# A change to a kernel

A Trainium2 kernel in raw Bass. Each change is traced through the code before it is run; then its result is given, and at the end why.

## The inputs

From the reference program:

~~~python
D_MODEL = 1024
BATCH = 1
SEQ = 1024
DEPTH = 1
MLA_HEADS = 8
QK_NOPE_DIM = 128
QK_ROPE_DIM = 64
V_HEAD_DIM = 128
Q_LORA_RANK = 384
KV_LORA_RANK = 256
MLA_WIDTH = MLA_HEADS * V_HEAD_DIM
QK_HEAD_DIM = QK_NOPE_DIM + QK_ROPE_DIM
ROPE_THETA = 10000.0
ATTN_BLOCK = 128
SSM_HEAD_DIM = 64
SSM_HEADS = 16
SSM_WIDTH = SSM_HEADS * SSM_HEAD_DIM
SSM_GROUPS = 2
SSM_STATE = 128
CONV_WIDTH = 4
CHUNK = 128
CONV_CH = SSM_WIDTH + 2 * SSM_GROUPS * SSM_STATE
MIX_WIDTH = MLA_WIDTH + SSM_WIDTH
IN_SPLITS = (Q_LORA_RANK, KV_LORA_RANK + QK_ROPE_DIM, MLA_WIDTH, CONV_CH, SSM_HEADS, SSM_WIDTH)
IN_WIDTH = sum(IN_SPLITS)
DEEPNORM_ALPHA = (2.0 * DEPTH) ** 0.25
DEEPNORM_BETA = (8.0 * DEPTH) ** -0.25
RMS_EPS = 1e-6
LN_EPS = 1e-5
kernel_name = "hybrid_mla_ssd_parallel_heads_deepnorm_adaln"
_drawn_inputs = setup_inputs
def setup_inputs(seed: int = 0) -> dict:
    key = jax.random.key(seed)
    ks = jax.random.split(key, 20)
    f32 = jnp.float32
    n = lambda k, shape, s: jax.random.normal(k, shape, f32) * s
    L = DEPTH
    dt0 = jnp.exp(jax.random.uniform(ks[12], (L, SSM_HEADS), f32, math.log(1e-3), math.log(1e-1)))
    return {
        "x": jax.random.normal(ks[0], (BATCH, SEQ, D_MODEL), f32),
        "c": jax.random.normal(ks[1], (BATCH, D_MODEL), f32),
        "positions": jnp.broadcast_to(jnp.arange(SEQ, dtype=jnp.int32), (BATCH, SEQ)),
        "w_ada": n(ks[2], (L, D_MODEL, 3 * D_MODEL), 0.5 * D_MODEL ** -0.5),
        "b_ada": n(ks[3], (L, 3 * D_MODEL), 0.02),
        "w_in": n(ks[4], (L, D_MODEL, IN_WIDTH), D_MODEL ** -0.5),
        "q_norm_g": 1.0 + n(ks[5], (L, Q_LORA_RANK), 0.05),
        "w_qb": n(ks[6], (L, Q_LORA_RANK, MLA_HEADS * QK_HEAD_DIM), Q_LORA_RANK ** -0.5),
        "kv_norm_g": 1.0 + n(ks[7], (L, KV_LORA_RANK), 0.05),
        "w_kvb": n(ks[8], (L, KV_LORA_RANK, MLA_HEADS * (QK_NOPE_DIM + V_HEAD_DIM)), KV_LORA_RANK ** -0.5),
        "conv_w": n(ks[9], (L, CONV_WIDTH, CONV_CH), CONV_WIDTH ** -0.5),
        "conv_b": n(ks[10], (L, CONV_CH), 0.02),
        "dt_bias": dt0 + jnp.log(-jnp.expm1(-dt0)),
        "a_log": jnp.log(jax.random.uniform(ks[13], (L, SSM_HEADS), f32, 1.0, 16.0)),
        "d_skip": 1.0 + n(ks[14], (L, SSM_HEADS), 0.1),
        "ssm_norm_g": 1.0 + n(ks[15], (L, SSM_WIDTH), 0.05),
        "w_out": n(ks[16], (L, MIX_WIDTH, D_MODEL), DEEPNORM_BETA * MIX_WIDTH ** -0.5),
        "ln_g": 1.0 + n(ks[17], (L, D_MODEL), 0.05),
        "ln_b": n(ks[18], (L, D_MODEL), 0.02),
    }
def setup_inputs(seed=0):
    import zlib
    import numpy as np
    out = dict(_drawn_inputs(seed))
    spreads = {}
    factors = {'b_ada': 5.685,
     'q_norm_g': 8.0,
     'w_qb': 4.023,
     'kv_norm_g': 8.0,
     'conv_b': 8.0,
     'd_skip': 5.303,
     'ssm_norm_g': 6.446,
     'ln_b': 2.909}
    for name, (base, spread) in spreads.items():
        noise = np.random.default_rng([zlib.crc32(name.encode()), seed]).standard_normal(out[name].shape)
        drawn = base * np.exp(spread * noise) if base else spread * noise
        out[name] = __import__('jax').numpy.asarray(drawn.astype(out[name].dtype))
    for name, factor in factors.items():
        out[name] = (out[name] * factor).astype(out[name].dtype)
    return out
~~~

## The kernel

This version passes the check below. Parts that the changes do not touch are left out, as marked.

~~~python
from contextlib import ExitStack
import numpy as np
import concourse.bass as bass
from concourse import mybir
F32 = mybir.dt.float32
F32R = mybir.dt.float32r
I32 = mybir.dt.int32
ALU = mybir.AluOpType
ACT = mybir.ActivationFunctionType
AX = mybir.AxisListType
P = 128
D = 1024
S = 1024
KT = D // P
HB = 512
NHALF = S // HB
HEADS = 8
ROPE = 64
# ... lines 19 to 26 left out
CHUNKS = S // P
# ... lines 28 to 36 left out
RMS_EPS = 1e-6
LN_EPS = 1e-5
SCALE = 192.0 ** -0.5
NEG = -1.0e30
MAGIC = 12582912.0
PI2_A = 6.28125
PI2_B = 0.0019350051879882812
PI2_C = float(2 * np.pi - 6.28125 - 0.0019350051879882812)
RT = 4
# ... lines 46 to 51 stand in the diff
    scy = nc.dram_tensor("ssm_scratch", [NST, P, S], F32).ap()
    scg = nc.dram_tensor("ssm_gated_scratch", [NST, P, S], F32).ap()
    sco = nc.dram_tensor("attn_scratch", [HEADS, P, S], F32).ap()
    ctx = ExitStack()
    with ctx:
        def at(offset, spec):
            made = []
            for name, shape, dt in spec:
                made.append(nc.alloc_sbuf_tensor_at(name, shape, dt, offset=offset))
                offset += -(-int(np.prod(shape[1:])) * 4 // 32) * 32
            return made, offset
# ... lines 63 to 73 stand in the diff
        (cx,), e = at(reg_a, [("cx", [P, 13, S], F32)])
        assert e <= reg_b
        (qlh, qll, ckh, ckl, hwr, hwh, hwl), e = at(reg_a, [
            ("qlh", [P, QLT, S], F32R), ("qll", [P, QLT, S], F32R), ("ckh", [P, KLT, S], F32R),
            ("ckl", [P, KLT, S], F32R), ("hwr", [P, 1280], F32), ("hwh", [P, 1280], F32R), ("hwl", [P, 1280], F32R)])
# ... lines 79 to 81 left out
        (uh, ul, wraw, wh, wl, ost), b1 = at(reg_b, [
            ("uh", [P, KT, S], F32R), ("ul", [P, KT, S], F32R), ("wraw", [P, 2, KT, P], F32),
            ("wh", [P, 2, KT, P], F32R), ("wl", [P, 2, KT, P], F32R), ("ost", [P, 2, S], F32)])
        (acc, wada, uf, vrow), e = at(b1, [("acc", [P, 2, 2 * P], F32), ("wada", [P, 4, KT, 2 * P], F32),
                                           ("uf", [P, 2, S], F32), ("vrow", [NVEC, P], F32)])
        assert e <= limit
        (qk, xr, rb), e = at(b1, [("qk", [P, LAT, S], F32), ("xr", [P, 2, S + 4], F32), ("rb", [P, 2, S], F32)])
# ... lines 89 to 96 stand in the diff
        hd = [at(reg_b + i * 28 * 1024, [
            (f"qnh{i}", [P, S], F32R), (f"qnl{i}", [P, S], F32R), (f"knh{i}", [P, S], F32R),
            (f"knl{i}", [P, S], F32R), (f"qr{i}", [P, S], F32R), (f"vh{i}", [P, CHUNKS, P], F32R),
            (f"vl{i}", [P, CHUNKS, P], F32R)])[0] for i in range(2)]
        (rl, pth, ptl, prob, zs, ob), ta_at = at(reg_b + 56 * 1024, [
            ("rl", [P, 2, S], F32), ("pth", [P, CHUNKS, HB], F32R), ("ptl", [P, CHUNKS, HB], F32R),
# ... lines 103 to 117 left out
        def bk(i):
            return bank[i // 2][:, i % 2, :]
# ... lines 120 to 127 left out
        small_in = sem("small_in")
        x_in = [sem(f"x_in{k}") for k in range(KT)]
# ... lines 130 to 145 left out
        w_hi = sem("w_hi")
        w_split = sem("w_split")
        proj_ready = sem("proj_ready")
        proj_evac = sem("proj_evac")
        dt_v = sem("dt_v")
        dt_abs = sem("dt_abs")
        dt_log = sem("dt_log")
        dt_done = sem("dt_done")
# ... lines 154 to 156 left out
        ss_mm = sem("ss_mm")
        root_ready = sem("root_ready")
        lat_ready = sem("lat_ready")
        z_out = [sem("z_out0"), sem("z_out1")]
        dvec = sem("dve_chain")
# ... lines 162 to 167 stand in the diff
        acb_ready = sem("acb_ready")
        exa_ready = sem("exa_ready")
        arg_ready = sem("arg_ready")
        dec_ready = sem("dec_ready")
        g_ready = sem("g_ready")
# ... lines 173 to 241 left out
        block = ctx.enter_context(nc.Block())
        class Chain:
            def __init__(self, eng, s):
                self.eng, self.s, self.n, self.base = eng, s, 0, 0
            def link(self, ins):
                ins.then_inc(self.s, 1)
                self.n += 1
                self.eng.wait_ge(self.s, self.base + self.n)
            def loop(self, i, per):
                self.start, self.per = self.n, per
                self.base, self.n = self.start + per * i, 0
            def end(self, count):
                assert self.n == self.per, (self.n, self.per)
                self.base, self.n = 0, self.start + self.per * count
# ... lines 256 to 261 stand in the diff
        def rope_sum(eng, h):
            eng.wait_ge(qr_swapped, 32 * h + 32)
            eng.tensor_tensor(ta[:], ta[:], tb[:], ALU.add).then_inc(qr_sum, 1)
        def rope_low(eng, b, h):
            qr = hd[b][4]
            eng.wait_ge(qr_hi, h + 1)
            eng.tensor_tensor(qr[64:128, :], ta[64:128, :], qr[64:128, :].bitcast(F32),
                              ALU.subtract).then_inc(qr_ready, 1)
        w3 = w_in[0].rearrange("(k p) n -> p k n", p=P)
        @block.sync
        def _(sp):
            sp.dma_start(ccol[:], c[0].rearrange("(p t) -> p t", t=KT)).then_inc(c_in, 16)
            def vectors():
# ... lines 275 to 280 left out
                    (vrow[89:97], ssmg[0].rearrange("(t p) -> t p", p=P)),
                ):
                    sp.dma_start(dst, src).then_inc(vec_in, 16)
            def small_inputs():
# ... lines 285 to 293 stand in the diff
            for k in range(KT):
                sp.dma_start(xin[:, :, k * P:(k + 1) * P],
                             x[0, :, k * P:(k + 1) * P].rearrange("(s p) n -> p s n", p=P)).then_inc(x_in[k], 16)
                if k >= 4:
# ... lines 298 to 301 left out
                if k == 0:
                    vectors()
                    sp.dma_start(wraw[:, 0, :, 0:ROPE], w3[:, :, W_KV_ROPE:W_KV_ROPE + ROPE]).then_inc(w_in_sem[0], 16)
                    sp.dma_start(wraw[:, 0, :, ROPE:ROPE + 16], w3[:, :, W_DT:W_DT + 16]).then_inc(w_in_sem[0], 16)
                    sp.dma_start(wraw[:, 1], w3[:, :, 0:P]).then_inc(w_in_sem[1], 16)
# ... lines 307 to 310 left out
            def load_tile(p, col, wait):
                src = w3[:, :, bass.ds(address(col), P)]
                if wait is not None:
                    sp.wait_ge(w_split, wait)
                sp.dma_start(wraw[:, p], src).then_inc(w_in_sem[p], 16)
            def store_z(tile, p, i):
                dst = scr[bass.ds(address(i), 1)]
                sp.wait_ge(proj_evac, tile)
                sp.dma_start(dst, ost[:, p, :]).then_inc(z_out[p], 16)
            def store_y(i):
                col = address(i * P)
                sp.wait_ge(y_evac, 4 * i + 4)
                sp.dma_start(scy[:, :, bass.ds(col, P)].rearrange("j p l -> p j l"), xd[:]).then_inc(y_out, 16)
            for t in range(2, 6):
                load_tile(t % 2, (t - 1) * P, t - 1)
                if t == 3:
                    sp.wait_ge(xt_ready, KT)
# ... lines 328 to 364 left out
            def latent(t):
                sp.wait_ge(w_split, 33 + t if t < 2 else 34)
                if t >= 2:
                    sp.wait_ge(lat_split, t - 1)
                sp.dma_start(wraw[:, t % 2], scr[t].rearrange("p (k n) -> p k n", n=P)).then_inc(lat_in[t % 2], 16)
            sp.wait_ge(stage_ready, CHUNKS)
# ... lines 371 to 382 left out
            sp.wait_ge(y_out, 16 * CHUNKS + 16)
            sp.wait_ge(proj_ready, 68)
            sp.wait_ge(y_evac, 4 * CHUNKS)
# ... lines 386 to 390 left out
            def mixed_and_weights(n):
# ... lines 392 to 397 left out
                src = sco[kt] if kt < HEADS else scg[kt - HEADS]
                sp.dma_start(mxr[q][:], src[:, half * HB:(half + 1) * HB]).then_inc(mx_in[q], 16)
            def head_io(h, fill):
                if fill and not (isinstance(h, int) and h == HEADS - 2):
                    head_weights(h + 2, h + 2)
                z_att, z_ssm, head = address(h + Z_ATT0), address(h + Z_SSM0), address(h)
# ... lines 404 to 415 left out
                sp.dma_start(rl[:, 1, :], scy[bass.ds(head, 1)]).then_inc(y_in, 16)
# ... lines 417 to 419 left out
                sp.dma_start(scg[bass.ds(head, 1)], rl[:, 1, :]).then_inc(yg_out, 16)
                sp.wait_ge(o_ready, 2 * h + 2)
                sp.dma_start(sco[bass.ds(head, 1)], ob[:]).then_inc(o_out, 16)
# ... lines 423 to 443 left out
            for q in range(RT):
                sp.wait_ge(done[q], 16 * CHUNKS // RT)
        @block.gpsimd
        def _(pool):
            ch = Chain(pool, poolc)
            ch.link(pool.memset(ident[:], 0.0))
            pool.affine_select(ident[:], ident[:], pattern=[[-1, P]], compare_op=ALU.not_equal, fill=1.0,
                               base=0, channel_multiplier=1).then_inc(consts, 1)
            ch.link(pool.memset(mask_qk[:], 0.0))
            pool.affine_select(mask_qk[:], mask_qk[:], pattern=[[-1, P]], compare_op=ALU.is_ge, fill=NEG,
                               base=0, channel_multiplier=1).then_inc(consts, 1)
            ch.link(pool.memset(mask_ls[:], 0.0))
            pool.affine_select(mask_ls[:], mask_ls[:], pattern=[[1, P]], compare_op=ALU.is_ge, fill=NEG,
                               base=0, channel_multiplier=-1).then_inc(consts, 1)
            pool.memset(ones[:], 1.0).then_inc(consts, 1)
            def split_tile(p, tile, cols=P):
# ... lines 460 to 471 stand in the diff
            split_tile(1, 3)
            with pool.Fori(2, 9) as j:
                for p in range(2):
                    split_tile(p, 2 * j + p)
            with pool.Fori(0, CHUNKS) as i:
                split_tile(0, 2 * i + 18)
                pool.wait_ge(stage_ready, i + 1)
                pool.wait_ge(y_out, 16 * i + 16)
                pool.tensor_tensor(xd[:], stg[:, 0:NST, :], dsk[:].unsqueeze(2).to_broadcast([P, NST, P]),
                                   ALU.mult).then_inc(xd_ready, 1)
                split_tile(1, 2 * i + 19)
            def weights_low(h, part):
                r = HW_PART[part]
                pool.wait_ge(hw_hi, 2 * h + part + 1)
                pool.tensor_tensor(hwl[:, r], hwr[:, r], hwh[:, r].bitcast(F32), ALU.subtract).then_inc(hw_split, 1)
            for t in range(LAT):
# ... lines 488 to 492 left out
                pool.tensor_tensor(lo, wraw[:, t % 2].rearrange("p k n -> p (k n)"), hi.bitcast(F32),
                                   ALU.subtract).then_inc(lat_split, 1)
            def ssm_tile(h, g):
                pool.wait_ge(y_in, 16 * h + 16)
                pool.wait_ge(zy_in, 16 * h + 16)
                pool.tensor_tensor(rl[:, 1, :], rl[:, 1, :], rl[:, 0, :], ALU.mult).then_inc(yg_ready, 1)
                pool.wait_ge(yg_ready, h + 1)
                ch.link(pool.tensor_tensor(rl[:, 0, :], rl[:, 1, :], rl[:, 1, :], ALU.mult))
                pool.tensor_tensor(sqa[:, g, :], sqa[:, g, :], rl[:, 0, :], ALU.add).then_inc(sqa_ready, 1)
# ... lines 502 to 505 left out
            def fold_gate(n):
                pool.wait_ge(ow_in[n % RING], 16 * (n // RING + 1))
                pool.tensor_tensor(owr[n % RING][:], owr[n % RING][:], gate_b[:], ALU.mult).then_inc(ow_gated, 1)
# ... lines 509 to 515 left out
            pool.wait_ge(y_evac, 4 * CHUNKS)
# ... lines 517 to 537 left out
        def _(pe):
# ... lines 539 to 543 left out
            def modulation(k):
                pe.wait_ge(ada_acc, k + 1)
                for part in range(2):
                    mm = pe.matmul(bk(6)[:, 2 * k + part:2 * k + part + 1], acc[:, k % 2, part * P:(part + 1) * P],
                                   ones[:, 0:1], start=True, stop=True)
                mm.then_inc(mod_mm, 1)
# ... lines 550 to 557 left out
            def proj_mm(p, n, k, start, stop, cols=P):
                r = slice(n * HB, (n + 1) * HB)
                return three(bk(2 * p + n)[0:cols], wh[:, p, k, 0:cols], wl[:, p, k, 0:cols],
                             uh[:, k, r], ul[:, k, r], start, stop)
            x_transposes(0)
            pe.wait_ge(vec_in, 16 * 6)
            pe.transpose(bk(7)[:, 0:NVEC], vrow[:], ident[0:NVEC, 0:NVEC]).then_inc(colv_mm, 1)
            modulation(0)
            for k in range(KT):
# ... lines 567 to 569 left out
                if k == 0:
                    pe.wait_ge(w_split, 2)
                if k < KT - 2:
                    pe.wait_ge(u_split, k + 1)
                else:
# ... lines 575 to 581 stand in the diff
                pe.wait_ge(w_split, tile + 1)
                for n in range(NHALF):
                    pe.wait_ge(proj_evac, 2 * tile + n - 3)
                    for k in range(KT):
                        mm = proj_mm(p, n, k, k == 0, k == KT - 1)
                    mm.then_inc(proj_ready, 1)
# ... lines 588 to 591 left out
            pe.wait_ge(uf_ready, KT)
            for n in range(2):
                mm = pe.matmul(bk(4 + n), ones[:], cx[:, 0, n * HB:(n + 1) * HB], start=True, stop=True)
            mm.then_inc(gate_mm, 1)
# ... lines 596 to 599 left out
            for g in range(2):
                for n in range(2):
                    mm = pe.matmul(bk(4 + 2 * g + n), ones[:], rb[:, g, n * HB:(n + 1) * HB], start=True, stop=True)
            mm.then_inc(ss_mm, 1)
# ... lines 604 to 606 left out
            def proj_part(p, n, part, tile):
                if part == 0:
                    if n == 0:
                        pe.wait_ge(w_split, tile + 1)
                    pe.wait_ge(proj_evac, 2 * tile + n - 3)
                steps = [(k, q) for k in range(KT) for q in range(3)][8 * part:8 * part + 8]
                for k, q in steps:
                    a = wl if q == 2 else wh
                    b = ul if q == 1 else uh
                    mm = pe.matmul(bk(2 * p + n), a[:, p, k, :], b[:, k, n * HB:(n + 1) * HB],
                                   start=(k == 0 and q == 0), stop=(k == KT - 1 and q == 2))
                if part == 2:
# ... lines 619 to 631 stand in the diff
                if r >= 2:
                    pe.wait_ge(y_evac, 4 * c + r - 1)
                for i in range(2):
                    j = 2 * r + i
                    d = bk(6 + r % 2)[:, i * 256:(i + 1) * 256]
                    pe.matmul(d, xdt[:, j * P:(j + 1) * P], dec[:, r % 2, i * 256:(i + 1) * 256], start=True, stop=False)
                    mm = pe.matmul(d, state[:, j * P:(j + 1) * P], cts[:, r % 2, i * 256:(i + 1) * 256],
                                   start=False, stop=True)
                mm.then_inc(y_ready, 1)
            def chunk(c, fills):
# ... lines 642 to 644 left out
                    for _ in range(count):
                        p, n, part = next(parts)
                        proj_part(p, n, part, 2 * c + 18 + p)
                fill(fills[0])
                pe.wait_ge(stage_ready, c + 1)
# ... lines 650 to 656 stand in the diff
                mm.then_inc(t_ready, 1)
                fill(fills[1])
                acum_rows(0, c)
                fill(fills[2])
                acum_rows(1, c)
# ... lines 662 to 668 left out
                y_round(2, c)
                fill(fills[6])
                y_round(3, c)
                fill(fills[7])
                if isinstance(c, int) and c == CHUNKS - 1:
# ... lines 674 to 680 stand in the diff
            with pe.Fori(1, CHUNKS - 1) as c:
                chunk(c, (2, 2, 1, 2, 2, 1, 1, 1))
            chunk(CHUNKS - 1, (2, 2, 1, 2, 2, 1, 1, 1))
            pe.wait_ge(lat_split, QLT)
            pe.wait_ge(proj_evac, 68)
            wq = [t[:, 0:768].rearrange("p (k n) -> p k n", n=256) for t in (hwh, hwl)]
            wk = [t[:, 768:1280].rearrange("p (k n) -> p k n", n=256) for t in (hwh, hwl)]
            def head_proj(u, b, h):
# ... lines 689 to 699 left out
                if u < 4:
                    m0 = P * (u // 2)
                    for k in range(QLT):
                        mm = three(bk7, wq[0][:, k, m0:m0 + P], wq[1][:, k, m0:m0 + P], qlh[:, k, r], qll[:, k, r],
                                   k == 0, k == QLT - 1)
                elif u < 8:
                    m0 = P * (u // 2 - 2)
                    for k in range(KLT):
                        mm = three(bk7, wk[0][:, k, m0:m0 + P], wk[1][:, k, m0:m0 + P], ckh[:, k, r], ckl[:, k, r],
                                   k == 0, k == KLT - 1)
                else:
                    for j in range(4):
                        t = 4 * (u - 8) + j
                        mm = pe.transpose(bk7[:, j * P:(j + 1) * P], vt[:, t * P:(t + 1) * P], ident[:])
                mm.then_inc(hp_ready, 1)
            def scores(i, b, h):
# ... lines 716 to 724 left out
                for k0 in range(0, end, HB):
# ... lines 726 to 732 left out
                    mm = pe.matmul(d, qr[:, q], krl[:, k], start=False, stop=True)
                mm.then_inc(s_ready, 1)
            def turn_probs(i, h):
                pe.wait_ge(p_ready, 8 * h + i + 1)
                for t0 in range(0, i + 1, 4):
# ... lines 738 to 740 left out
                    for t in range(t0, min(i + 1, t0 + 4)):
                        mm = pe.transpose(bk(4 + n % 2)[:, (t - t0) * P:(t - t0 + 1) * P],
                                          prob[:, i % 2, t * P:(t + 1) * P], ident[:])
                    mm.then_inc(pt_ready, 1)
            def values(g, b, h):
# ... lines 746 to 752 left out
                for t in range(last + 1):
                    c0 = max(0, t - 4 * g) * P
                    mm = three(bk(6)[:, c0:HB], vh[:, t, :], vl[:, t, :], pth[:, t, c0:HB], ptl[:, t, c0:HB],
                               t == 0, t == last)
                mm.then_inc(pv_ready, 1)
# ... lines 758 to 765 left out
            def out_rows(n, s):
# ... lines 767 to 775 left out
                rows = slice(s * P, (s + 1) * P)
                for col in range(2):
                    c = slice(col * HB, (col + 1) * HB)
                    mm = three(bk(2 * s + col), mxh[q][:, rows], mxl[q][:, rows], owh[q][:, c], owl[q][:, c],
                               kt == 0, kt == 15)
                if kt == 15:
                    mm.then_inc(bank_done, 1)
                elif s == RT - 1:
                    mm.then_inc(o_mm, 1)
            def head(h, b, fill):
# ... lines 786 to 807 left out
            pe.wait_ge(y_evac, 4 * CHUNKS)
# ... lines 809 to 825 left out
            for s in range(RT):
                for n in range(28, 32):
                    out_rows(n, s)
        @block.scalar
# ... lines 830 to 836 stand in the diff
            for k in range(KT):
                act.wait_ge(mod_mm, k + 1)
                for part in range(2):
                    j = 8 * part + k
                    m = act.activation(modc[:, j:j + 1], bk(6)[:, 2 * k + part:2 * k + part + 1], ACT.Identity,
                                       bias=colv[:, j:j + 1])
# ... lines 843 to 846 left out
                for dst in (uf[:, k % 2, :], uh[:, k, :]):
                    m = act.activation(dst, bank[2][:].rearrange("p a b -> p (a b)"), ACT.Identity,
                                       bias=modc[:, k:k + 1], scale=modc[:, 8 + k:9 + k])
                m.then_inc(uf_ready, 1)
            def high(p, arrived, tile, cols=P):
# ... lines 852 to 854 left out
                act.activation(wh[:, p, :, 0:cols], wraw[:, p, :, 0:cols], ACT.Copy).then_inc(w_hi, 1)
            def evac(tile, p, dst):
                for n in range(NHALF):
                    act.wait_ge(proj_ready, 2 * tile + n + 1)
# ... lines 859 to 876 stand in the diff
                if t == 3:
                    act.wait_ge(csn_arg, 1)
                    act.activation(csn[:], csn[:], ACT.Sin).then_inc(csn_ready, 1)
                if t == 4:
# ... lines 881 to 883 left out
                if t == 5:
                    act.wait_ge(kr_sum, 1)
                    act.activation(krh[:], ropex, ACT.Copy).then_inc(krh_ready, 1)
            def conv_tile(j, p, free, before):
# ... lines 888 to 891 left out
                if before is not None:
                    act.wait_ge(conv_done, j)
                    act.activation(cx[:, before, :], cx[:, before, :], ACT.Silu).then_inc(silu_done, 1)
# ... lines 895 to 897 left out
            for g in range(2):
                act.activation(rb[:, g, :], bank[2 + g][:].rearrange("p a b -> p (a b)"), ACT.Sqrt,
                               bias=rcst[:, 3:4], scale=1.0 / (384, 256)[g]).then_inc(root_ready, 1)
# ... lines 901 to 910 left out
            act.activation(cx[:, CONVT - 1, :], cx[:, CONVT - 1, :], ACT.Silu).then_inc(silu_done, 1)
            def z_half(i, p, n):
# ... lines 913 to 915 left out
                act.activation(ost[:, p, n * HB:(n + 1) * HB], bk(2 * p + n), ACT.Silu).then_inc(proj_evac, 1)
            def exp_rows(r, c):
                act.wait_ge(acb_ready, 4 * c + r + 1)
                act.activation(exa[:, r % 2, :], bk(4 + r % 2), ACT.Exp).then_inc(exa_ready, 1)
            def exp_decay(r, c):
                act.wait_ge(arg_ready, 4 * c + r + 1)
                act.activation(dec[:, r % 2, :], dec[:, r % 2, :], ACT.Exp).then_inc(dec_ready, 1)
            def chunk(c, more):
# ... lines 924 to 945 left out
                act.wait_ge(arg_ready, 4 * c + 4)
                if more:
                    act.activation(cdv[:, 2, :], cdv[:, 1, :], ACT.Exp).then_inc(dte_ready, 1)
# ... lines 949 to 956 left out
            def weights_high(h, part):
# ... lines 958 to 962 left out
                act.activation(hwh[:, r], hwr[:, r], ACT.Copy).then_inc(hw_hi, 1)
            def latent_high(t):
                hi = qlh[:, t, :] if t < QLT else ckh[:, t - QLT, :]
                act.wait_ge(lat_in[t % 2], 16 * (t // 2 + 1))
                act.activation(hi, wraw[:, t % 2].rearrange("p k n -> p (k n)"), ACT.Copy).then_inc(lat_hi, 1)
# ... lines 968 to 990 left out
            def probs(i, b, h):
# ... lines 992 to 995 left out
                act.activation(prob[:, i % 2, 0:n], bank[i % 2][:].rearrange("p a b -> p (a b)")[:, 0:n], ACT.Exp,
                               bias=small[:, 8 + i % 2:9 + i % 2], scale=SCALE,
# ... lines 998 to 1014 left out
            def out_high(n):
# ... lines 1016 to 1027 left out
                act.activation(owh[q][:], owr[q][:], ACT.Copy).then_inc(e_hi, 1)
# ... lines 1029 to 1031 left out
                act.activation(mxh[q][:], mxr[q][:], ACT.Copy).then_inc(e_hi, 1)
            def head(h, b, fill, more=True):
# ... lines 1034 to 1073 left out
            def deviation(s):
                act.wait_ge(stat_ready, s + 1)
                act.activation(bns[:, s, 16:17], bns[:, s, 13:14], ACT.Sqrt, bias=small[:, 20:21]).then_inc(root_ln, 1)
# ... lines 1077 to 1094 left out
        def _(dve):
            ch = Chain(dve, dvec)
            dve.memset(small[:, 20:21], LN_EPS).then_inc(eps_ready, 1)
            dve.wait_ge(c_in, 16)
            def scaled_sum(dst, w):
                ch.link(dve.tensor_scalar(dst, w(0), ccol[:, 0:1], None, ALU.mult))
                for t in range(1, KT):
                    ins = dve.scalar_tensor_tensor(dst, w(t), ccol[:, t:t + 1], dst, ALU.mult, ALU.add)
# ... lines 1103 to 1105 left out
            for k in range(KT):
# ... lines 1107 to 1110 left out
                if k == 0:
                    dve.wait_ge(colv_mm, 1)
                    ch.link(dve.tensor_copy(colv[:], bk(7)[:, 0:NVEC]))
                    dve.tensor_scalar(colv[:, 8:16], colv[:, 8:16], 1.0, None, ALU.add).then_inc(colv_ready, 1)
            for k in (KT - 2, KT - 1):
                u_low(dve, k).then_inc(u_split_last, 1)
            dve.wait_ge(w_hi, 3)
# ... lines 1118 to 1137 stand in the diff
            ch.link(dve.tensor_scalar(turns, ang[:], 1.0 / (2 * np.pi), rcst[:, 2:3], ALU.mult, ALU.add))
            ch.link(dve.tensor_scalar(turns, turns, MAGIC, None, ALU.add))
            ch.link(dve.tensor_scalar(turns, turns, MAGIC, None, ALU.subtract))
            for part in (PI2_A, PI2_B, PI2_C):
                ch.link(dve.scalar_tensor_tensor(ang[:], turns, -part, ang[:], ALU.mult, ALU.add))
            ch.link(dve.tensor_scalar(ang[:], ang[:], rcst[:, 1:2], None, ALU.add))
# ... lines 1144 to 1147 left out
            dve.tensor_tensor(ropex, ropex, csn[:], ALU.mult).then_inc(kr_t, 1)
            dve.wait_ge(kr_swapped, 32)
            dve.tensor_tensor(ropex, ropex, ropes, ALU.add).then_inc(kr_sum, 1)
            dve.wait_ge(krh_ready, 1)
            dve.tensor_tensor(krl[:], ropex, krh[:].bitcast(F32), ALU.subtract).then_inc(kr_ready, 1)
# ... lines 1153 to 1163 left out
            dve.tensor_tensor(rb[:, 1, :], rb[:, 1, :], sqs, ALU.add).then_inc(sq_ready, 1)
            for p in range(2):
                ch.link(dve.memset(xr[:, p, 0:3], 0.0))
            def conv(j, p, taps, bias, dst):
# ... lines 1168 to 1171 left out
                dve.scalar_tensor_tensor(dst, xr[:, p, 0:S], taps(0), dst, ALU.mult, ALU.add).then_inc(conv_done, 1)
# ... lines 1173 to 1178 left out
            for t in range(LAT):
                g = 0 if t < QLT else 1
                dve.scalar_tensor_tensor(qk[:, t, :], qk[:, t, :], colv[:, C_QG + t:C_QG + t + 1], rb[:, g, :],
                                         ALU.mult, ALU.mult).then_inc(lat_ready, 1)
            ch.loop(0, 6)
            with dve.Fori(1, 6) as j2:
                ch.base, ch.n = ch.start + 6 * (j2 - 1), 0
                for p in range(2):
                    j = 2 * j2 + p
                    conv(j, p, lambda k, j=j: colv[:, bass.ds(j + (C_CONVW + 12 * k), 1)],
                         colv[:, bass.ds(j + C_CONVB, 1)], cx[:, bass.ds(j, 1), :].rearrange("p a s -> p (a s)"))
            ch.end(5)
# ... lines 1191 to 1196 stand in the diff
            def ssd_round(r, c):
                g = r // 2
                dve.wait_ge(exa_ready, 4 * c + r + 1)
# ... lines 1200 to 1208 stand in the diff
                ex = exa[:, r % 2, :].rearrange("p (h l) -> p h l", h=4)
                dve.tensor_tensor(cts[:, r % 2, :].rearrange("p (h l) -> p h l", h=4), ex,
                                  stg[:, 10 + g, :].unsqueeze(1).to_broadcast([P, 4, P]), ALU.mult)
                dve.wait_ge(dec_ready, 4 * c + r + 1)
                de = dec[:, r % 2, :].rearrange("p (h l) -> p h l", h=4)
                dve.tensor_tensor(de, de, cbs[:, g * P:(g + 1) * P].unsqueeze(1).to_broadcast([P, 4, P]),
                                  ALU.mult).then_inc(g_ready, 1)
            def y_out_round(r, c):
# ... lines 1217 to 1219 left out
                v = bk(6 + r % 2).rearrange("p (j l) -> p j l", j=2)
                for q in range(2):
                    rows = slice(64 * q, 64 * q + 64)
                    ins = dve.tensor_tensor(xd[rows, 2 * r:2 * r + 2, :], v[rows, :, q * P:(q + 1) * P],
                                            xd[rows, 2 * r:2 * r + 2, :], ALU.add)
# ... lines 1225 to 1238 stand in the diff
                ssd_round(1, c)
                y_out_round(0, c)
                ssd_round(2, c)
                y_out_round(1, c)
# ... lines 1243 to 1249 left out
                dve.tensor_tensor(xdte[:].rearrange("p (h d) -> p h d", h=16), xdt[:].rearrange("p (h d) -> p h d", h=16),
                                  cdv[:, 2, :].unsqueeze(2).to_broadcast([P, 16, 64]), ALU.mult).then_inc(xdte_ready, 1)
                y_out_round(3, c)
                st3 = state[:].rearrange("p (h d) -> p h d", h=16)
                dve.tensor_tensor(st3, st3, cdv[:, 0, :].unsqueeze(2).to_broadcast([P, 16, 64]),
                                  ALU.mult).then_inc(state_decayed, 1)
# ... lines 1256 to 1262 left out
            def lo_part(u, b, h):
# ... lines 1264 to 1269 left out
                if u < 2:
                    dve.tensor_tensor(qnl[:, r], unit_bank(u, h), qnh[:, r].bitcast(F32), ALU.subtract).then_inc(hp_evac, 1)
                elif u < 4:
# ... lines 1273 to 1275 left out
                    dve.tensor_tensor(ta[:, r], unit_bank(u, h), csn[:, r], ALU.mult).then_inc(hp_evac, 1)
                elif u < 6:
                    dve.tensor_tensor(knl[:, r], unit_bank(u, h), knh[:, r].bitcast(F32), ALU.subtract).then_inc(hp_evac, 1)
                elif u >= 8:
                    t = 4 * (u - 8)
                    dve.tensor_tensor(vl[:, t:t + 4, :], unit_bank(u, h).rearrange("p (t v) -> p t v", v=P),
                                      vh[:, t:t + 4, :].bitcast(F32), ALU.subtract).then_inc(hp_evac, 1)
            def row_max(i, h):
# ... lines 1284 to 1289 left out
                dve.tensor_scalar(small[:, 8 + i % 2:9 + i % 2], small[:, 4 + i % 2:5 + i % 2], -SCALE, None,
                                  ALU.mult).then_inc(s_max, 1)
            def normalise(i, h):
# ... lines 1293 to 1295 left out
                dve.tensor_scalar(prob[:, i % 2, 0:n], prob[:, i % 2, 0:n], small[:, 16 + i % 2:17 + i % 2], None,
                                  ALU.mult).then_inc(p_ready, 1)
            def turned_low(i, h):
                for t0 in range(0, i + 1, 4):
# ... lines 1300 to 1303 left out
                    dve.tensor_tensor(ptl[:, t0:t0 + w, q], bk(4 + n % 2)[:, 0:w * P].rearrange("p (t q) -> p t q", q=P),
                                      pth[:, t0:t0 + w, q].bitcast(F32), ALU.subtract).then_inc(pt_split, 1)
            def gate_out(g, h):
# ... lines 1307 to 1312 left out
                dve.tensor_tensor(ob[:, r], bk(6), zs[:, r], ALU.mult).then_inc(o_ready, 1)
# ... lines 1314 to 1317 left out
            def out_low(n):
                q, half, kt = n % RING, n // 16, n % 16
                if kt >= HEADS:
# ... lines 1321 to 1324 left out
                    dve.scalar_tensor_tensor(mxr[q][:], mxr[q][:], colv[:, C_SG + j:C_SG + j + 1],
                                             rs[:, j // 4, half * HB:(half + 1) * HB], ALU.mult,
                                             ALU.mult).then_inc(mx_norm, 1)
                dve.wait_ge(e_hi, 2 * n + 1)
                dve.tensor_tensor(owl[q][:], owr[q][:], owh[q][:].bitcast(F32), ALU.subtract).then_inc(e_split, 1)
                dve.wait_ge(e_hi, 2 * n + 2)
                dve.tensor_tensor(mxl[q][:], mxr[q][:], mxh[q][:].bitcast(F32), ALU.subtract).then_inc(e_split, 1)
            def head(h, b, fill):
# ... lines 1333 to 1377 left out
            def scales(s):
                dve.wait_ge(root_ln, s + 1)
                ch.link(dve.reciprocal(bns[:, s, 17:18], bns[:, s, 16:17]))
                dve.scalar_tensor_tensor(bns[:, s, 18:19], bns[:, s, 12:13], -1.0, bns[:, s, 17:18], ALU.mult,
                                         ALU.mult).then_inc(var_ready, 1)
            def gain(s):
                dve.wait_ge(norm_ready, s + 1)
                dve.tensor_tensor(yn[:, s % RT, :], yn[:, s % RT, :], lgb[:], ALU.mult).then_inc(gain_ready, 1)
                dve.wait_ge(gain_ready, s + 1)
                dve.tensor_tensor(yn[:, s % RT, 0:HB], yn[:, s % RT, 0:HB], lbb[:, 0:HB], ALU.add).then_inc(y_final, 1)
# ... lines 1388 to 1403 left out
            for s in range(RT, CHUNKS):
                ch.link(residual(s))
                statistics(s)
                if s > RT:
                    gain(s - 1)
                scales(s)
# ... lines 1410 to 1420 stand in the diff
    nc = bacc.Bacc("TRN2", target_bir_lowering=False, num_devices=1)
    arrays, args = {}, []
    for name in _INS:
# ... lines 1424 to 1431 stand in the diff
    return r.results[0]["out_0"]
~~~

## The check

Each version is built for the chip and then run in the instruction-level simulator with its race detector on. The run must end, and the outputs must be finite and agree with the reference within bounds. A version can fail by a data race, a semaphore race, a deadlock, NaN or inf, wrong values, a read of memory that it has not written, or a refusal by the build. The simulator fills memory that was never written with NaN and refuses most reads of bytes that still belong to an earlier tile.

## Change 1, to the kernel above

~~~diff
--- before.py
+++ after.py
@@ -46,6 +46,8 @@
 RING = 4
 TURNED = (0, 1, 2, 3, 4, 6, 8, 10)
 DT0, AC0 = 64, 96
+B0 = 64
+R_HI, R_LO, R_SEL, NROPEC = 4, 5, 6, 14
 def build_layer(nc, x, c, pos, w_ada, b_ada, w_in, qg, w_qb, kvg, w_kvb, conv_w, conv_b, dt_bias,
                 a_log, d_skip, ssmg, w_out, ln_g, ln_b, ropec, out):
     scr = nc.dram_tensor("proj_scratch", [21, P, S], F32).ap()
@@ -63,11 +65,11 @@
         def sem(name):
             return ctx.enter_context(nc.semaphore(name))
         base = -(-nc.sbuf_base // 64) * 64
-        (ident, ones, mask_qk, mask_ls, colv, modc, gate_b, dsk, dsr, dtb, alg, ccol, rcst, small), end_c = at(base, [
+        (ident, ones, mask_qk, mask_ls, colv, modc, gate_b, dsk, dsr, dtb, alg, ccol, rcst, selc, small), end_c = at(base, [
             ("ident", [P, P], F32), ("ones", [P, P], F32), ("mask_qk", [P, P], F32), ("mask_ls", [P, P], F32),
             ("colv", [P, NVEC], F32), ("modc", [P, 16], F32), ("gate_b", [P, D], F32), ("dsk", [P, NST], F32), ("dsr", [P, SSM_H], F32),
-            ("dtb", [P, 1], F32), ("alg", [P, 1], F32), ("ccol", [P, KT], F32), ("rcst", [P, 4], F32),
-            ("small", [P, 64], F32)])
+            ("dtb", [P, 1], F32), ("alg", [P, 1], F32), ("ccol", [P, KT], F32), ("rcst", [P, NROPEC], F32), ("selc", [P, 8], F32R),
+            ("small", [P, 32], F32)])
         reg_a, reg_b = end_c, end_c + 55 * 1024
         limit = nc.sbuf_usable_end
         (xin,), _ = at(reg_a, [("xin", [P, CHUNKS, D], F32)])
@@ -89,8 +91,9 @@
         assert e <= top
         posi = nc.alloc_sbuf_tensor_at("posi", [P, S], I32, offset=e - 8 * S)
         ropex, ropes, turns, dtv, sqs, dtw = cx[:, 8, :], cx[:, 9, :], cx[:, 10, :], cx[:, 11, :], cx[:, 10, :], rb[:, 1, :]
-        (stg, xdt, xdte, bdt, cbs, dec, exa, cts, state, xd, cdv), e = at(b1, [
-            ("stg", [P, 13, P], F32), ("xdt", [P, D], F32), ("xdte", [P, D], F32), ("bdt", [P, 3 * P], F32),
+        ach = nc.alloc_sbuf_tensor_at("ach", [P, S], F32R, offset=reg_a + 10 * S * 4)
+        (stg, bd, xdt, xdte, bdt, cbs, dec, exa, cts, state, xd, cdv), e = at(b1, [
+            ("stg", [P, 13, P], F32), ("bd", [P, 2, P], F32R), ("xdt", [P, D], F32), ("xdte", [P, D], F32), ("bdt", [P, B0 + 2 * P], F32),
             ("cbs", [P, 2 * P], F32), ("dec", [P, 2, HB], F32), ("exa", [P, 2, HB], F32),
             ("cts", [P, 2, HB], F32), ("state", [P, D], F32), ("xd", [P, NST, P], F32), ("cdv", [P, 3, SSM_H], F32)])
         assert e <= top
@@ -162,6 +165,7 @@
         poolc = sem("pool_chain")
         actc = sem("act_chain")
         stage_ready = sem("stage_ready")
+        bd_ready = sem("bd_ready")
         t_ready = sem("t_ready")
         bdt_ready = sem("bdt_ready")
         xdt_ready = sem("xdt_ready")
@@ -256,6 +260,8 @@
         def shift_right(pool, s):
             pool.wait_ge(gain_ready, s + 1)
             pool.tensor_tensor(yn[:, s % RT, HB:D], yn[:, s % RT, HB:D], lbb[:, HB:D], ALU.add).then_inc(y_final_pool, 1)
+        def dt_columns(w):
+            return w[:, 0, :, ROPE:P].rearrange("p k (r h) -> p k r h", h=16)
         def u_low(eng, k):
             eng.wait_ge(uf_ready, k + 1)
             return eng.tensor_tensor(ul[:, k, :], uf[:, k % 2, :], uh[:, k, :].bitcast(F32), ALU.subtract)
@@ -285,9 +291,9 @@
                 for dst, src in (
                     (gate_b[:], b_ada[0, 2 * D:3 * D].partition_broadcast(P)),
                     (dsr[:], d_skip[0].partition_broadcast(P)),
-                    (dtb[DT0:DT0 + 16], dt_bias[0].rearrange("(h a) -> h a", a=1)),
-                    (alg[DT0:DT0 + 16], a_log[0].rearrange("(h a) -> h a", a=1)),
                     (rcst[:], ropec),
+                    *[(dst[o:o + 16], src[0].rearrange("(h a) -> h a", a=1))
+                      for dst, src in ((dtb, dt_bias), (alg, a_log)) for o in range(DT0, P, 16)],
                 ):
                     sp.dma_start(dst, src).then_inc(small_in, 16)
             ada = w_ada[0].rearrange("(p t) (c k n) -> p t c k n", t=KT, k=KT, n=P)
@@ -460,12 +466,15 @@
                 pool.wait_ge(w_hi, tile + 1)
                 pool.tensor_tensor(wl[:, p, :, 0:cols], wraw[:, p, :, 0:cols], wh[:, p, :, 0:cols].bitcast(F32),
                                    ALU.subtract).then_inc(w_split, 1)
-            split_tile(0, 0, ROPE + 16)
+            pool.wait_ge(w_hi, 1)
+            pool.tensor_tensor(wl[:, 0, :, 0:ROPE], wraw[:, 0, :, 0:ROPE], wh[:, 0, :, 0:ROPE].bitcast(F32), ALU.subtract)
+            pool.tensor_tensor(dt_columns(wl), wraw[:, 0, :, ROPE:ROPE + 16].unsqueeze(2).to_broadcast([P, KT, 4, 16]),
+                               dt_columns(wh).bitcast(F32), ALU.subtract).then_inc(w_split, 1)
             split_tile(1, 1)
             for k in range(KT - 2):
                 u_low(pool, k).then_inc(u_split, 1)
             pool.wait_ge(u_split, KT - 2)
-            pool.wait_ge(small_in, 16 * 5)
+            pool.wait_ge(small_in, 16 * 11)
             for q in range(2):
                 ch.link(pool.tensor_copy(dsk[64 * q:64 * q + 64, :], dsr[64 * q:64 * q + 64, q:SSM_H:2]))
             pool.wait_ge(w_split, 3)
@@ -575,7 +584,7 @@
                     pe.wait_ge(u_split_last, k - (KT - 3))
                 for p in range(2):
                     for n in range(NHALF):
-                        mm = proj_mm(p, n, k, k == 0, k == KT - 1, ROPE + 16 if p == 0 else P)
+                        mm = proj_mm(p, n, k, k == 0, k == KT - 1)
                         if k == KT - 1:
                             mm.then_inc(proj_ready, 1)
             def proj_tile(p, tile):
@@ -619,13 +628,14 @@
                     mm.then_inc(proj_ready, 1)
             def acum_rows(r, c):
                 if r == 0:
+                    pe.wait_ge(bd_ready, c + 1)
                     pe.wait_ge(xdt_ready, c + 1)
                 if r >= 2:
                     pe.wait_ge(arg_ready, 4 * c + r - 1)
-                for i in range(4):
-                    j = AC0 + 4 * r + i
-                    mm = pe.matmul(bk(4 + r % 2)[:, i * P:(i + 1) * P], ident[:, j:j + 1].to_broadcast([P, P]),
-                                   stg[:, 12, :], start=True, stop=True)
+                for i in range(2):
+                    j = 2 * r + i
+                    mm = pe.matmul(bk(4 + r % 2)[:, 2 * i * P:2 * (i + 1) * P], selc[:, j:j + 1].to_broadcast([P, P]),
+                                   bd[:].rearrange("p q l -> p (q l)"), start=True, stop=True)
                 mm.then_inc(acb_ready, 1)
             def y_round(r, c):
                 pe.wait_ge(g_ready, 4 * c + r + 1)
@@ -650,7 +660,7 @@
                 pe.wait_ge(state_new, c + 1)
                 for j in range(8):
                     pe.transpose(bk(4 + j // 4)[:, (j % 4) * P:(j % 4 + 1) * P], stg[:, j, :], ident[:])
-                for q, j in enumerate((8, 9, 12)):
+                for q, j in enumerate((12, 8, 9)):
                     pe.transpose(bk(6)[:, q * P:(q + 1) * P], stg[:, j, :], ident[:])
                 for g in range(2):
                     mm = pe.matmul(bk(7)[:, g * P:(g + 1) * P], stg[:, 8 + g, :], stg[:, 10 + g, :], start=True, stop=True)
@@ -674,7 +684,7 @@
                     return
                 pe.wait_ge(xdte_ready, c + 1)
                 for g in range(2):
-                    mm = pe.matmul(bk(4 + g), bdt[:, g * P:(g + 1) * P], xdte[:, g * HB:(g + 1) * HB],
+                    mm = pe.matmul(bk(4 + g), bdt[:, B0 + g * P:B0 + (g + 1) * P], xdte[:, g * HB:(g + 1) * HB],
                                    start=True, stop=True)
                 mm.then_inc(st_ready, 1)
             chunk(0, (5, 1, 1, 1, 1, 1, 1, 1))
@@ -830,7 +840,9 @@
         def _(act):
             ch = Chain(act, actc)
             act.wait_ge(w_in_sem[0], 32)
-            act.activation(wh[:, 0, :, 0:ROPE + 16], wraw[:, 0, :, 0:ROPE + 16], ACT.Copy).then_inc(w_hi, 1)
+            act.activation(wh[:, 0, :, 0:ROPE], wraw[:, 0, :, 0:ROPE], ACT.Copy)
+            act.activation(dt_columns(wh), wraw[:, 0, :, ROPE:ROPE + 16].unsqueeze(2).to_broadcast([P, KT, 4, 16]),
+                           ACT.Copy).then_inc(w_hi, 1)
             act.wait_ge(w_in_sem[1], 16)
             act.activation(wh[:, 1], wraw[:, 1], ACT.Copy).then_inc(w_hi, 1)
             act.wait_ge(colv_ready, 1)
@@ -859,18 +871,18 @@
                     act.activation(dst[:, n * HB:(n + 1) * HB], bk(2 * p + n), ACT.Copy).then_inc(proj_evac, 1)
             high(0, 48, 2)
             high(1, 32, 3)
-            act.wait_ge(small_in, 16 * 5)
+            act.wait_ge(small_in, 16 * 11)
             for n in range(NHALF):
                 r = slice(n * HB, (n + 1) * HB)
                 act.wait_ge(proj_ready, 4 * 0 + 1 + n)
-                act.activation(dtv[DT0:DT0 + 16, r], bk(n)[DT0:DT0 + 16], ACT.Identity,
-                               bias=dtb[DT0:DT0 + 16]).then_inc(dt_v, 1)
+                act.activation(dtv[DT0:P, r], bk(n)[DT0:P], ACT.Identity,
+                               bias=dtb[DT0:P]).then_inc(dt_v, 1)
                 act.activation(ost[0:ROPE, 0, r], bk(n)[0:ROPE], ACT.Copy).then_inc(proj_evac, 1)
             evac(1, 1, qk[:, 0, :])
-            act.activation(small[DT0:DT0 + 16, 0:1], alg[DT0:DT0 + 16], ACT.Exp)
+            act.activation(small[DT0:P, 0:1], alg[DT0:P], ACT.Exp)
             act.wait_ge(dt_abs, 1)
-            ch.link(act.activation(dtw[DT0:DT0 + 16], dtw[DT0:DT0 + 16], ACT.Exp))
-            act.activation(dtw[DT0:DT0 + 16], dtw[DT0:DT0 + 16], ACT.Ln, bias=1.0).then_inc(dt_log, 1)
+            ch.link(act.activation(dtw[DT0:P], dtw[DT0:P], ACT.Exp))
+            act.activation(dtw[DT0:P], dtw[DT0:P], ACT.Ln, bias=1.0).then_inc(dt_log, 1)
             for t in range(2, 6):
                 evac(t, t % 2, qk[:, t - 1, :])
                 high(t % 2, 16 * (t // 2 + 2) + (16 if t % 2 == 0 else 0), t + 2)
@@ -1118,20 +1130,30 @@
             dve.wait_ge(w_split, 2)
             dve.tensor_tensor(wl[:, 0], wraw[:, 0], wh[:, 0].bitcast(F32), ALU.subtract).then_inc(w_split, 1)
             ch.link(dve.memset(cx[:, 12, :], 0.0))
+            dve.wait_ge(small_in, 16 * 11)
+            ch.link(dve.tensor_copy(selc[:], rcst[:, R_SEL:R_SEL + 8]))
             d16 = slice(DT0, DT0 + 16)
+            d64 = slice(DT0, P)
             dve.wait_ge(dt_v, 2)
-            dve.scalar_tensor_tensor(dtw[d16], dtv[d16], -1.0, dtv[d16], ALU.mult, ALU.min).then_inc(dt_abs, 1)
+            dve.scalar_tensor_tensor(dtw[d64], dtv[d64], -1.0, dtv[d64], ALU.mult, ALU.min).then_inc(dt_abs, 1)
             dve.wait_ge(dt_log, 1)
-            ch.link(dve.scalar_tensor_tensor(cx[d16, 12, :], dtv[d16], 0.0, dtw[d16], ALU.max, ALU.add))
-            ch.link(dve.tensor_scalar(dtv[d16], cx[d16, 12, :], small[d16, 0:1], -1.0, ALU.mult, ALU.mult))
+            ch.link(dve.scalar_tensor_tensor(cx[d64, 12, :], dtv[d64], 0.0, dtw[d64], ALU.max, ALU.add))
+            ch.link(dve.tensor_scalar(dtv[d64], cx[d64, 12, :], small[d64, 0:1], -1.0, ALU.mult, ALU.mult))
+            twice, rows = dtv[0:32], slice(0, 32)
             for k in range(CHUNKS):
                 r = slice(k * P, (k + 1) * P)
-                dve.tensor_tensor_scan(cx[AC0:AC0 + 16, 12, r], ones[d16, 0:P], dtv[d16, r], 0.0, ALU.mult,
+                dve.tensor_tensor_scan(cx[AC0:AC0 + 16, 12, r], ones[d16, 0:P], dtv[d16, r], 0.0, ALU.mult, ALU.add)
+                dve.tensor_tensor_scan(twice[:, r], ones[AC0:P, 0:P], dtv[AC0:P, r], 0.0, ALU.mult,
                                        ALU.add).then_inc(dt_done, 1)
+            dve.wait_ge(dt_done, CHUNKS)
+            ch.link(dve.tensor_copy(ach[rows], twice))
+            ch.link(dve.tensor_scalar(cx[rows, 12, :], twice, rcst[rows, R_LO:R_LO + 1], None, ALU.mult))
+            ch.link(dve.scalar_tensor_tensor(cx[rows, 12, :], ach[rows].bitcast(F32), rcst[rows, R_HI:R_HI + 1],
+                                             cx[rows, 12, :], ALU.mult, ALU.add))
             dve.wait_ge(gate_in, 16)
             scaled_sum(cx[:, 0, :], lambda t: cx[:, t, :]).then_inc(gate_acc, 1)
             dve.wait_ge(rope_in, 32)
-            dve.wait_ge(small_in, 16 * 5)
+            dve.wait_ge(small_in, 16 * 11)
             ang = csn
             ch.link(dve.tensor_copy(turns, posi[:]))
             ch.link(dve.tensor_scalar(ang[:], turns, rcst[:, 0:1], None, ALU.mult))
@@ -1191,6 +1213,7 @@
             dve.wait_ge(y_out, 16)
             dve.wait_ge(dt_done, CHUNKS)
             dve.wait_ge(silu_done, CONVT)
+            dve.memset(bd[:], 0.0)
             dve.memset(state[:], 0.0).then_inc(state_new, 1)
             def heads(v, a, b):
                 return v.rearrange("p (h l) -> p h l", h=a)
@@ -1200,9 +1223,9 @@
                 for i in range(4):
                     h = 4 * r + i
                     dve.scalar_tensor_tensor(dec[:, r % 2, i * P:(i + 1) * P], bk(4 + r % 2)[:, i * P:(i + 1) * P],
-                                             bdt[:, 256 + AC0 + h:257 + AC0 + h], mask_ls[:], ALU.subtract, ALU.add)
+                                             bdt[:, AC0 - DT0 + h:AC0 - DT0 + h + 1], mask_ls[:], ALU.subtract, ALU.add)
                 dve.tensor_tensor(cdv[:, 1, 4 * r:4 * r + 4], bk(4 + r % 2)[:, P - 1:HB:P],
-                                  bdt[:, 256 + AC0 + 4 * r:260 + AC0 + 4 * r], ALU.subtract).then_inc(arg_ready, 1)
+                                  bdt[:, AC0 - DT0 + 4 * r:AC0 - DT0 + 4 * r + 4], ALU.subtract).then_inc(arg_ready, 1)
                 dve.tensor_copy(cdv[:, 0, 4 * r:4 * r + 4], exa[:, r % 2, P - 1:HB:P])
                 if r >= 2:
                     dve.wait_ge(y_ready, 4 * c + r - 1)
@@ -1225,14 +1248,17 @@
                 ins.then_inc(y_evac, 1)
             def chunk(c, more):
                 dve.tensor_copy(stg[:], cx[:, :, bass.ds(c * P, P)]).then_inc(stage_ready, 1)
+                dve.wait_ge(stage_ready, c + 1)
+                dve.tensor_copy(bd[0:32, 0, :], stg[0:32, 12, :])
+                dve.tensor_copy(bd[32:64, 1, :], stg[0:32, 12, :]).then_inc(bd_ready, 1)
                 dve.wait_ge(t_ready, c + 1)
-                dve.tensor_copy(bdt[:], bk(6)[:, 0:3 * P]).then_inc(bdt_ready, 1)
+                dve.tensor_copy(bdt[:], bk(6)[:, DT0:3 * P]).then_inc(bdt_ready, 1)
                 dve.tensor_copy(cbs[:], bk(7)[:, 0:2 * P])
                 dve.wait_ge(bdt_ready, c + 1)
                 for n in range(2):
                     ins = dve.tensor_tensor(xdt[:, n * HB:(n + 1) * HB].rearrange("p (h d) -> p h d", h=8),
                                             bk(4 + n).rearrange("p (h d) -> p h d", h=8),
-                                            bdt[:, 256 + DT0 + 8 * n:264 + DT0 + 8 * n].unsqueeze(2).to_broadcast([P, 8, 64]),
+                                            bdt[:, 8 * n:8 * n + 8].unsqueeze(2).to_broadcast([P, 8, 64]),
                                             ALU.mult)
                 ins.then_inc(xdt_ready, 1)
                 ssd_round(0, c)
@@ -1410,11 +1436,18 @@
             gain(CHUNKS - 1)
 _INS = ["x", "c", "positions", "w_ada", "b_ada", "w_in", "q_norm_g", "w_qb", "kv_norm_g", "w_kvb", "conv_w", "conv_b",
         "dt_bias", "a_log", "d_skip", "ssm_norm_g", "w_out", "ln_g", "ln_b"]
-def rope_constants():
+def constants():
     half = ROPE // 2
     inv = (np.float32(1.0) / np.power(np.float32(10000.0), np.arange(half, dtype=np.float32) / np.float32(half))).astype(np.float32)
     phase = np.repeat([np.pi / 2, np.pi / 2, np.pi, 0.0], half)
-    return np.stack([np.tile(inv, 4), phase, phase / (2 * np.pi), np.full(P, RMS_EPS)], axis=1).astype(np.float32)
+    t = np.zeros((P, NROPEC), np.float32)
+    t[:, 0], t[:, 1], t[:, 2], t[:, 3] = np.tile(inv, 4), phase, phase / (2 * np.pi), RMS_EPS
+    t[0:16, R_HI], t[16:32, R_HI], t[16:32, R_LO] = 1.0, -1.0, 1.0
+    for j in range(8):
+        for block in range(2):
+            head = 2 * j + block
+            t[[32 * block + head, 32 * block + 16 + head], R_SEL + j] = 1.0
+    return t
 def kernel(**inputs):
     import concourse.bacc as bacc
     from concourse.bass_utils import run_bass_kernel_spmd
@@ -1424,8 +1457,8 @@
         a = np.ascontiguousarray(inputs[name])
         arrays[f"in_{name}"] = a
         args.append(nc.dram_tensor(f"in_{name}", a.shape, mybir.dt.from_np(a.dtype), kind="ExternalInput").ap())
-    arrays["in_rope_constants"] = rope_constants()
-    args.append(nc.dram_tensor("in_rope_constants", [P, 4], F32, kind="ExternalInput").ap())
+    arrays["in_constants"] = constants()
+    args.append(nc.dram_tensor("in_constants", [P, NROPEC], F32, kind="ExternalInput").ap())
     args.append(nc.dram_tensor("out_0", [1, S, D], F32, kind="ExternalOutput").ap())
     build_layer(nc, *args)
     r = run_bass_kernel_spmd(nc, [arrays], core_ids=[0])
~~~

### Trace

1. The diff, in order.
- Constants `B0 = 64`, `R_HI, R_LO, R_SEL, NROPEC = 4, 5, 6, 14`.
- SBUF: `rcst` 4→14 columns, new `selc` [P,8] F32R, `small` 64→32 columns.
- New `ach` at `reg_a + 10*S*4`, new `bd` [P,2,P] F32R, `bdt` 384→320 columns.
- New semaphore `bd_ready`; helper `dt_columns`.
- `small_in` DMAs 5→11; `dtb` and `alg` are filled on partitions 64..127.
- Pool and ACT replicate the 16 dt columns four times in tile 0.
- PE: tile 0 runs with M=128; `acum_rows` uses two 256-column F32R matmuls; transpose order becomes (12,8,9); the state matmul reads `bdt` at `B0`.
- ACT dt work widens to 64:128.
- DVE: `selc` copy, second scan, hi/lo rows, `bd` memset and copies, `bdt` offsets.
- The host table becomes [P,14].

2. Space. `rcst` goes 32→64 bytes, `selc` adds 32, `small` goes 256→128: `end_c` falls by 64. In the `stg` group `bd` adds 1024 and `bdt` loses 256, so the group ends at b1+38848 (was 38080). The line defining `top` is left out, so the total cannot be formed; the growth is 704 bytes net. The highest printed `small` column is 20, under 32.

3. Do the shifted buffers meet new owners? `bd` takes b1+6656..7680, inside old `qk[:,1]`. Its memset follows `dve.wait_ge(y_out, 16)`, `dt_done`, `silu_done`; `stg`, which covers 0..6656 and hence also part of `qk[:,1]`, is written behind the same printed waits. Later `prob` (b1..+8192), `zs` and `ob` land on `stg`, `bd`, `xdt`, `xdte` and the front of `bdt`. PE's last `bd` read precedes `acb_ready` 32, then exp, DVE and `y_evac` 32, which the head phase waits for in printed lines on SP, PE and Pool; ACT's own lines there are left out.

4. Tile 0 weights. `wraw[:, 0, :, 64:80]` becomes [P,8,1,16], broadcast to [P,8,4,16]; `dt_columns(wh)` is [P,8,4,16]. That is three free dims, fitting the three 3-D patterns the Trainium skill's page on DVE scalar operands names for tensor-tensor. All 128 columns of `wh` and `wl` are written before `w_split` 1. Is the uncounted first instruction covered? ACT is strict FIFO, and each Q7 core does its share in order, so the second instruction's completion covers the first. `load_tile(0, P, 1)` then overwrites `wraw[:,0]` only after both engines have read it.

5. `small_in`: gate_b, dsr and rcst make 3, plus two vectors times `range(64,128,16)` = 4 offsets, 8: total 11, and all printed waits say 16*11. Could DVE's earlier wait close a cycle? It precedes `dt_v` 2, which ACT already reaches only after the same wait, so no new dependency appears.

6. dt rows. PSUM rows 64..127 hold four dt copies. `dtb` and `alg` are filled there. `dtw` is `rb[:,1]`, over old `wada` and `uf`; the write waits for `dt_v`, hence for both tile-0 projections, hence for all u splits. The wider partitions have the same order.

7. Scans. First: out `cx[96:112,12]`, inputs at 64. Second: out `cx[0:32,11]`, inputs `ones[96:128]` and `dtv[96:128]`, both in quadrant 3. The two-input quadrant condition on the Trainium skill's VectorE page is therefore not met. Output rows 0..15 and 16..31 are both acum copies and do not overlap the input rows. `dt_done` rises once per trip, reaching 8 at the last; DVE waits 8 before `ach`.

8. Hi/lo. `ach` is the rounded value. Rows 0..15: R_LO 0, R_HI 1 gives hi. Rows 16..31: twice − hi gives lo. All are linked. Is `ach` (`cx[:,10]`) shared with live data? `turns` is written after it on DVE; `sqs` has to survive until the later `rb` addition, so its data follows `turns`. `xin` covers only rows 0..7 of `cx`. It does not collide.

9. `cx[:,12]` rows: 0..31 hi/lo, 64..79 dt, 96..111 acum, 80..95 and 112..127 finite dt copies, the rest memset zero. After the new transpose order bank 6 is [row 12 | B0 | B1]. Copying columns 64:384 gives 320, equal to the `bdt` width. Thus dt is at 0..15, acum at 32..47 (`AC0 - DT0` = 32), and B at 64. Round 0 reads 32..35; round 3 reads 44..47; `xdt` reads 0..7 and 8..15; the state matmul reads 64..191 and 192..319. Every moved reader agrees.

10. Selector. j=0: rows 0 and 16 (head 0), 33 and 49 (head 1). j=5: 10, 26, 43, 59. j=7: 14, 30, 47, 63. `bd[0:32,0]` and `bd[32:64,1]` hold the hi/lo rows, all else zero, so the product is head 2j in columns 0..127 and 2j+1 in 128..255. With j=2r+i at output 256i, heads 4r..4r+3 come in the order DVE reads. hi+lo in F32R keeps near-fp32 accuracy against the separately scanned fp32 acum.

11. `bd` ordering. DVE writes stg, waits `stage_ready` c+1 (own producer), copies twice, increments `bd_ready` to c+1. PE waits for it at r=0: 1, then 4, then 8 on chunks 0, 3, 7. Does chunk c+1 overwrite while PE reads? DVE's round 3 waits `exa_ready` 4c+4, which ACT gives after `acb_ready` 4c+4, after PE's last matmul on `bd`. So no overlap. The memset of `bd` precedes the stg copy in FIFO order, and the wait on that copy's increment separates it from the `bd` copies. `selc` was linked long before `bd_ready`, so PE's read of it is covered.

12. Operands. `dve.memset(bd[:], 0.0)` writes an F32R tile, and `selc[...]` is a zero-step F32R stationary operand. The Trainium skill does not say whether either is refused. The matmul output is 256 fp32 columns, within one bank. `bd` rows 32..63 from `stg` 0..31 is a one-input copy between quadrants with legal starts.

13. Forecast: no printed line leads to a fault. The riskiest new access is DVE's rewrite of `bd` at the next chunk, closed by `dve.wait_ge(exa_ready, 4 * c + r + 1)` at r=3. What stays open is a build refusal, from `top` or from the F32R memset. A pass is likelier.

Verdict before the run: it passes the check (chance of passing: 77 in 100).

### Result

The version was refused by the build.

~~~text
AssertionError: memset: ap has dtype dt.float32r, which MEMSET cannot write (the compiler back end fails NEFF generation with NCC_IXCG864, an ISA check); memset a float32 bitcast of the access pattern instead, ap.bitcast(dt.float32), which fills it with the constant's float32 bits (a float32r matmul truncates the low 12 mantissa bits of whatever the tile holds)
  line 1463, in kernel: build_layer(nc, *args)
  line 1106, in build_layer: @block.vector
  line 1216, in _: dve.memset(bd[:], 0.0)
~~~

## Trying a fix

The message rejects `dve.memset(bd[:], 0.0)` at its line 1216 because MEMSET cannot write `dt.float32r`. Change 1 allocates `bd` as `("bd", [P, 2, P], F32R)` and adds that memset with the tile's own dtype, so the added memset sets the refusal off. Step 12 of the trace raises this operand without settling it. The selector matmul reads `bd` as F32R, and `bd` still has to be zero in `bd[0:32, 1, :]` and `bd[32:64, 0, :]`, where the two copies into `bd[0:32, 0, :]` and `bd[32:64, 1, :]` do not write. A repair can therefore fill the same 256 words per partition through an F32 view. The bits of 0.0 are all zero, so the truncation of 12 mantissa bits changes nothing. The other printed memsets write F32 tiles, and no second F32R memset is printed; `selc` and `ach` are written by `tensor_copy`.

~~~diff
--- before.py
+++ after.py
@@ -1214,5 +1214,5 @@
             dve.wait_ge(dt_done, CHUNKS)
             dve.wait_ge(silu_done, CONVT)
-            dve.memset(bd[:], 0.0)
+            dve.memset(bd[:].bitcast(F32), 0.0)
             dve.memset(state[:], 0.0).then_inc(state_new, 1)
             def heads(v, a, b):
~~~

The F32 view gives MEMSET a dtype it can write and covers the same bytes, so that refusal goes. No count, wait, offset or space total moves. The remaining risk is a fault that the early stop hid: a refusal of the zero-step F32R operand `selc[:, j:j + 1].to_broadcast([P, P])`, or a race or wrong value in the new rows. Steps 8 to 11 hold on the printed lines, so a pass is likelier. Chance of passing: 80 in 100.

The patched version passed the check.

The run confirms the cause: with the F32 view the build accepts the memset, and the operands and waits of change 1 pass the check; the patched version was not run on a chip. The patch cures the fault. It adds no order and gives up no part of the change, since `bd` stays F32R and the same bytes are zeroed. The printed lines show no second place to mend.

## Why change 1 failed

The deciding rule comes from the build's message: MEMSET may not write through a float32r access pattern, while a float32 view of the same tile may be used. The order of events and the values play no part.

Before the change nothing printed broke the rule. `acum_rows` read the F32 tiles `ident` and `stg`, and no F32R tile was cleared. The change moved that matmul to F32R operands, and its block layout brought the need for zeros.

On a chip. The build refuses this version, so no program exists and nothing reaches a chip.

The trace in hindsight. Step 12 reached the exact line: "`dve.memset(bd[:], 0.0)` writes an F32R tile". It left open whether that is refused. Step 13 listed the F32R memset as an open ground for a build refusal, yet it also held that no printed line leads to a fault and that a pass is likelier. The first is false, since this printed line is the fault, and the run went against the second.

The printed code gave a reason for doubt. Every other printed memset targets an F32 tile: `ident`, `mask_qk`, `mask_ls`, `ones`, `small`, `xr`, `cx[:, 12, :]`, `state`. The printed F32R writes come from activations, `tensor_tensor` and `tensor_copy`. No printed line in the passing kernel shows MEMSET accepting F32R. That does not prove the rule, but it left the operand's legality unsupported.

The other doubts, the zero-step F32R `selc` operand and the unseen `top` limit, did not stop the patched version, which passed with both. Step 2's net growth of 704 bytes and step 9's `bdt` offsets recount correctly.

To carry over. When a change fills a tile by MEMSET, with zero or any other constant, check the dtype of the access pattern it is given: this build refuses float32r and accepts the float32 bitcast. Float32r writes by copies, activations or subtractions elsewhere are no evidence for memset.
